# A change to a kernel

A Trainium2 kernel in Tile. Each change is traced through the code before it is run; then its result is given, and at the end why.

## The inputs

From the reference program:

~~~python
D_MODEL = 1024
BATCH = 1
SEQ = 512
DEPTH = 1
FOURIER_GROUPS = 4
FOURIER_WIDTH = D_MODEL // 2
FOURIER_GROUP_DIM = FOURIER_WIDTH // FOURIER_GROUPS
MLA_HEADS = 8
QK_NOPE_DIM = 64
QK_ROPE_DIM = 32
V_HEAD_DIM = (D_MODEL // 2) // MLA_HEADS
Q_LORA_RANK = 384
KV_LORA_RANK = 256
Q_BLOCK = 128
ROPE_THETA = 10000.0
D_FF = 2816
NORM_EPS = 1e-6
N_ADA = 9
W_IN_COLS = FOURIER_WIDTH + Q_LORA_RANK + KV_LORA_RANK + QK_ROPE_DIM + 2 * D_MODEL
SPLIT_1 = FOURIER_WIDTH
SPLIT_2 = SPLIT_1 + Q_LORA_RANK
SPLIT_3 = SPLIT_2 + KV_LORA_RANK
SPLIT_4 = SPLIT_3 + QK_ROPE_DIM
kernel_name = "hybrid_fourier_mla_macaron_adaln_encoder"
_drawn_inputs = setup_inputs
def setup_inputs(seed: int = 0) -> dict:
    key = jax.random.key(seed)
    ks = jax.random.split(key, 24)
    f32 = jnp.float32
    def w(k, shape, fan_in, gain=1.0):
        return (jax.random.normal(k, shape, f32) * (gain * fan_in ** -0.5)).astype(f32)
    def gain(k, shape):
        return 1.0 + 0.02 * jax.random.normal(k, shape, f32)
    L, D = DEPTH, D_MODEL
    x = jax.random.normal(ks[0], (BATCH, SEQ, D), f32)
    c = jax.random.normal(ks[1], (BATCH, D), f32)
    offs = jax.random.randint(ks[2], (BATCH, 1), 0, 1024, dtype=jnp.int32)
    positions = (offs + jnp.arange(SEQ, dtype=jnp.int32)[None, :]).astype(jnp.int32)
    return {
        "x": x,
        "c": c,
        "positions": positions,
        "ada_w": w(ks[3], (L, D, N_ADA * D), D, 0.2),
        "ada_b": 0.02 * jax.random.normal(ks[4], (L, N_ADA * D), f32),
        "ffn1_norm": gain(ks[5], (L, D)),
        "ffn1_w_gate": w(ks[6], (L, D, D_FF), D),
        "ffn1_w_up": w(ks[7], (L, D, D_FF), D),
        "ffn1_w_down": w(ks[8], (L, D_FF, D), D_FF),
        "mix_norm": gain(ks[9], (L, D)),
        "w_in": w(ks[10], (L, D, W_IN_COLS), D),
        "q_norm": gain(ks[11], (L, Q_LORA_RANK)),
        "w_q_up": w(ks[12], (L, Q_LORA_RANK, MLA_HEADS * (QK_NOPE_DIM + QK_ROPE_DIM)), Q_LORA_RANK),
        "kv_norm": gain(ks[13], (L, KV_LORA_RANK)),
        "w_kv_up": w(ks[14], (L, KV_LORA_RANK, MLA_HEADS * (QK_NOPE_DIM + V_HEAD_DIM)), KV_LORA_RANK),
        "w_fourier_out": w(ks[15], (L, FOURIER_WIDTH, D), FOURIER_WIDTH),
        "w_mla_out": w(ks[16], (L, MLA_HEADS * V_HEAD_DIM, D), MLA_HEADS * V_HEAD_DIM),
        "w_out": w(ks[17], (L, D, D), D),
        "ffn2_norm": gain(ks[18], (L, D)),
        "ffn2_w_gate": w(ks[19], (L, D, D_FF), D),
        "ffn2_w_up": w(ks[20], (L, D, D_FF), D),
        "ffn2_w_down": w(ks[21], (L, D_FF, D), D_FF),
        "final_norm": gain(ks[22], (D,)),
    }
def setup_inputs(seed=0):
    import zlib
    import numpy as np
    out = dict(_drawn_inputs(seed))
    spreads = {}
    factors = {'ada_b': 4.585,
     'ffn1_norm': 8.0,
     'mix_norm': 8.0,
     'q_norm': 8.0,
     'w_q_up': 8.0,
     'kv_norm': 8.0,
     'w_kv_up': 5.728,
     'w_mla_out': 5.274,
     'ffn2_norm': 64.0,
     'final_norm': 8.194}
    for name, (base, spread) in spreads.items():
        noise = np.random.default_rng([zlib.crc32(name.encode()), seed]).standard_normal(out[name].shape)
        drawn = base * np.exp(spread * noise) if base else spread * noise
        out[name] = __import__('jax').numpy.asarray(drawn.astype(out[name].dtype))
    for name, factor in factors.items():
        out[name] = (out[name] * factor).astype(out[name].dtype)
    return out
~~~

## The kernel

This version passes the check below. Lines that stand in the diff are not repeated here, as marked.

~~~python
from contextlib import ExitStack
import numpy as np
import concourse.bass as bass
import concourse.tile as tile
from concourse import mybir
from concourse.masks import make_identity
from concourse._compat import with_exitstack
F32 = mybir.dt.float32
F32R = mybir.dt.float32r
I32 = mybir.dt.int32
AF = mybir.ActivationFunctionType
ALU = mybir.AluOpType
AX = mybir.AxisListType
PSUM = bass.MemoryType.PSUM
P = 128
D = 1024
S = 512
HALF = S // 2
DFF = 2816
NF = DFF // P
NC = D // P
NADA = 9
HEADS = 8
NOPE, ROPE, VD = 64, 32, 64
QR, KVR = 384, 256
FW = 512
NG = FW // P
EPS = 1e-6
# ... lines 29 to 34 stand in the diff
    c1 = 6.28125
    c2 = float(np.float32(np.floor((two_pi - c1) * 2.0**20) / 2.0**20))
    c3 = float(np.float32(two_pi - c1 - c2 + 2.4492935982947064e-16))
    d = float(np.remainder(np.longdouble(2.0**13), np.longdouble("6.28318530717958647692528676655900577")))
    e = float(np.remainder(np.longdouble(2.0**22), np.longdouble("6.28318530717958647692528676655900577")))
    d = d - two_pi if d > np.pi else d
    e = e - two_pi if e > np.pi else e
    d1, e1 = np.round(d * 1024) / 1024, np.round(e * 1024) / 1024
    return (c1, c2, c3), (d1, d - d1), (e1, e - e1)
@with_exitstack
def encoder_layer(ctx: ExitStack, tc: tile.TileContext, a: dict):
# ... lines 46 to 59 stand in the diff
    def slot32():
        return flex.tile([P, 2, S], F32, tag="f", name=nm("g"))
    def fetch(src, n):
# ... lines 63 to 77 stand in the diff
        nc.tensor.matmul(out, lhsT=ll, rhs=rh, start=False, stop=last)
# ... lines 79 to 106 stand in the diff
        nc.vector.scalar_tensor_tensor(raw, raw, 1.0, cb, op0=ALU.mult, op1=ALU.mult,
                                       accum_out=mod[:, j:j + 1])
        nc.vector.tensor_add(mod[:, j:j + 1], mod[:, j:j + 1], cols["ada_b"][:, j:j + 1])
    def mod_of(block, c=None):
        return mod[:, block * NC:(block + 1) * NC] if c is None else mod[:, block * NC + c:block * NC + c + 1]
    G = {k: const.tile([P, NC], F32, name="G" + k) for k in ("1", "2", "3")}
    gate = {k: const.tile([P, NC], F32, name="gate" + k) for k in ("1", "3")}
    def make_G(key, norm, sc, c):
        nc.vector.scalar_tensor_tensor(G[key][:, c:c + 1], mod_of(sc, c), 1.0, cols[norm][:, c:c + 1],
# ... lines 116 to 122 stand in the diff
        nc.vector.tensor_scalar(ms[:, :nt], tot[:, :nt], 1.0 / n, EPS, op0=ALU.mult, op1=ALU.add)
        r = tmp.tile([P, 4], F32, tag="r", name=nm("r"))
        nc.gpsimd.tensor_tensor(r[:, :nt], ms[:, :nt], nhalf[:, :nt], op=ALU.pow)
# ... lines 126 to 132 stand in the diff
        def __init__(self, width):
            self.acc = tmp.tile([P, S], F32, tag="ssum", name=nm("ssum"))
            self.width, self.n = width, 0
        def add(self, src):
            w = self.width
            if self.n == 0:
                nc.scalar.activation(self.acc[:, :w], src, AF.Square)
            else:
                sq = tmp.tile([P, S], F32, tag="sq", name=nm("sq"))
# ... lines 142 to 176 stand in the diff
                for m in range(NC):
                    dh, dl = unit(wd[m, :, f0:f0 + nk, :], nk * P)
                    out = pbank()
                    for k in range(nk):
                        ks = slice(k * P, (k + 1) * P)
                        mm3(out, dh[:, ks], dl[:, ks], act[k][:, 0], act[k][:, 1], k == 0, k == nk - 1)
                    nc.vector.scalar_tensor_tensor(xs(m), out, gate[gk][:, m:m + 1], xs(m),
                                                   op0=ALU.mult, op1=ALU.add)
            else:
                units = []
                for m in range(0, NC, 2):
                    raw = wpool.tile([P, SLOT], F32, tag="raw", name=nm("raw"))
                    for j in range(2):
                        nc.sync.dma_start(raw[:, j * nk * P:(j + 1) * nk * P], wd[m + j, :, f0:f0 + nk, :])
                    units.append(split(raw, 2 * nk * P))
                for lo, hi in halves:
                    ssq = SumSq(hi - lo)
                    for m in range(NC):
                        dh, dl = units[m // 2]
                        out = pbank()
                        for k in range(nk):
                            ks = slice(((m % 2) * nk + k) * P, ((m % 2) * nk + k + 1) * P)
                            mm3(out[:, :hi - lo], dh[:, ks], dl[:, ks], act[k][:, 0, lo:hi], act[k][:, 1, lo:hi],
                                k == 0, k == nk - 1)
                        nc.vector.scalar_tensor_tensor(xs(m, lo, hi), out[:, :hi - lo], gate[gk][:, m:m + 1],
                                                       xs(m, lo, hi), op0=ALU.mult, op1=ALU.add)
                        ssq.add(xs(m, lo, hi))
                    after(lo, hi, ssq)
            f0 += nk
# ... lines 206 to 321 stand in the diff
        nc.vector.tensor_add(eo[:, :HALF], t[:, :HALF], t[:, HALF:])
        nc.vector.tensor_sub(eo[:, HALF:], t[:, :HALF], t[:, HALF:])
# ... lines 324 to 339 stand in the diff
                rs = slice(s * HALF + j * P, s * HALF + (j + 1) * P)
                mm3(p[:, j * HALF:(j + 1) * HALF], uf[g][:, 0, rs], uf[g][:, 1, rs], csh[:, :HALF], csl[:, :HALF],
# ... lines 342 to 354 stand in the diff
        pv = po.rearrange("p (s m) -> p s m", s=2)
# ... lines 356 to 443 stand in the diff
        out = pbank()
        for k in range(4):
            ks = slice(k * P, (k + 1) * P)
            mm3(out, wh[:, ks], wl[:, ks], oat[k][:, 0], oat[k][:, 1], k == 0, k == 3)
        t = tmp.tile([P, S], F32, tag="sg", name=nm("yb"))
        nc.vector.tensor_mul(t, out, gb[m // 2][:, m % 2])
        nc.gpsimd.tensor_add(t, t, ya(m))
# ... lines 451 to 457 stand in the diff
        for k in range(4):
            ks = slice(k * P, (k + 1) * P)
            mm3(out, wh[:, ks], wl[:, ks], ym[k][:, 0], ym[k][:, 1], k == 0, k == 3)
        nc.vector.scalar_tensor_tensor(xs(m), out, mod_of(G2, m), xs(m), op0=ALU.mult, op1=ALU.add)
    units = []
    for m in range(0, NC, 2):
        raw = wpool.tile([P, SLOT], F32, tag="raw", name=nm("raw"))
        for j in range(2):
            nc.sync.dma_start(raw[:, j * 4 * P:(j + 1) * 4 * P], a["wout"][m + j, :, 4:8, :])
        units.append(split(raw, SLOT))
    h3 = [slot() for _ in range(NC)]
    for lo, hi in halves:
        ssq = SumSq(hi - lo)
        for m in range(NC):
            wh, wl = units[m // 2]
            out = pbank()
            for k in range(4):
                ks = slice(((m % 2) * 4 + k) * P, ((m % 2) * 4 + k + 1) * P)
                mm3(out[:, :hi - lo], wh[:, ks], wl[:, ks], ym[4 + k][:, 0, lo:hi], ym[4 + k][:, 1, lo:hi],
                    k == 0, k == 3)
# ... lines 478 to 485 stand in the diff
        for m in range(NC):
            t = tmp.tile([P, S], F32, tag="t", name=nm("fin"))
# ... lines 488 to 494 stand in the diff
    return np.ascontiguousarray(w.reshape(k // P, P, m // P, P).transpose(2, 1, 0, 3))
def _chunks(v):
    return np.ascontiguousarray(v.reshape(-1, P).T)
def _constants():
    f32 = np.float32
    row = np.arange(P) % 64
    i = (np.arange(P) % 16).astype(f32)
    freq = (f32(1) / np.power(10000.0, (i * f32(2) / f32(ROPE)).astype(np.float64)).astype(f32)).astype(f32)
    phase = np.where(row < 32, f32(np.pi / 2), f32(0)).astype(f32)
    sgn = np.where((row >= 32) & (row < 48), f32(-1), f32(1)).astype(f32)
    smat = (np.arange(64)[:, None] % 32 == np.arange(P)[None, :] % 32).astype(f32)
    n = np.arange(P)
    ang = 2 * np.pi * ((n[:, None] * n[None, :]) % P) / P
    cs = np.concatenate([np.cos(ang), np.sin(ang)], axis=1).astype(f32)
    td = np.zeros((2, P, 4, HALF))
    for s in range(2):
        for j in range(2):
            t = j * P + np.arange(P)[:, None]
            k = 2 * np.arange(HALF)[None, :] + s
            ang = 2 * np.pi * ((t * k) % S) / S
            td[s, :, 2 * j] = np.cos(ang) / 256
            td[s, :, 2 * j + 1] = -np.sin(ang) / 256
    return freq, phase, sgn, smat, cs, td.reshape(2, P, 4 * HALF).astype(f32)
def kernel(**inputs):
    import concourse.bacc as bacc
    from concourse.bass_utils import run_bass_kernel_spmd
    v = {k: np.asarray(t) for k, t in inputs.items()}
    freq, phase, sgn, smat, cs, td = _constants()
    s1, s2, s3, s4 = FW, FW + QR, FW + QR + KVR, FW + QR + KVR + ROPE
    rot = np.arange(s3, s4)
    swap = np.concatenate([rot[16:], rot[:16]])
    rope = np.concatenate([rot, swap])
    win_cols = np.concatenate([rope, rope, np.arange(s2, s3), np.arange(s1, s2), np.arange(0, s1),
                               np.arange(s4, s4 + 2 * D)])
    q_cols, k_cols, v_cols = [], [], []
    for h in range(HEADS):
        q0, k0 = h * (NOPE + ROPE), h * (NOPE + VD)
        nope = np.arange(q0, q0 + NOPE)
        r = np.arange(q0 + NOPE, q0 + NOPE + ROPE)
        r = np.concatenate([r, r[16:], r[:16]])
        q_cols += [nope, r] if h % 2 == 0 else [r, nope]
        k_cols.append(np.arange(k0, k0 + NOPE))
        v_cols.append(np.arange(k0 + NOPE, k0 + NOPE + VD))
    q_cols, k_cols, v_cols = map(np.concatenate, (q_cols, k_cols, v_cols))
    small = np.concatenate([
        _chunks(v["ada_b"][0]), _chunks(v["ffn1_norm"][0]), _chunks(v["mix_norm"][0]), _chunks(v["ffn2_norm"][0]),
        _chunks(v["final_norm"]), _chunks(v["q_norm"][0]), _chunks(v["kv_norm"][0]),
        freq[:, None], phase[:, None], sgn[:, None]], axis=1)
    arrays = {
        "small": small,
        "c": v["c"],
        "positions": v["positions"],
        "xT": v["x"][0].T,
# ... lines 548 to 553 stand in the diff
        "wv": v["w_kv_up"][0][:, v_cols].reshape(2, P, HEADS * VD).transpose(1, 0, 2),
        "wfo": _units(v["w_fourier_out"][0]),
        "wmo": _units(v["w_mla_out"][0]),
        "wout": _units(v["w_out"][0]),
        "smat": smat, "cs": cs, "td": td,
    }
    arrays = {f"in_{k}": np.ascontiguousarray(t) for k, t in arrays.items()}
    nc = bacc.Bacc("TRN2", target_bir_lowering=False, num_devices=1)
    args = {}
    for k, t in arrays.items():
        args[k[3:]] = nc.dram_tensor(k, t.shape, mybir.dt.from_np(t.dtype), kind="ExternalInput").ap()
    args["out"] = nc.dram_tensor("out_y", (D, S), F32, kind="ExternalOutput").ap()
    args["xd"] = nc.dram_tensor("x_kept", (NC // 2, P, 2, S), F32, kind="Internal").ap()
    with tile.TileContext(nc) as tc:
        encoder_layer(tc, args)
    r = run_bass_kernel_spmd(nc, [arrays], core_ids=[0])
    return np.ascontiguousarray(np.asarray(r.results[0]["out_y"]).T)[None]
~~~

## The check

Each version is built for the chip and then run in the instruction-level simulator with its race detector on. The run must end, and the outputs must be finite and agree with the reference within bounds. A version can fail by a data race, a semaphore race, a deadlock, NaN or inf, wrong values, a read of memory that it has not written, or a refusal by the build. The simulator fills memory that was never written with NaN and refuses most reads of bytes that still belong to an earlier tile. Tile gives a tile its slot at its first write; tiles of one tag take their slots in the order in which the code first writes them, while other ready work may be reordered; a deadlock over slots is found when the kernel is built. The race detector takes semaphore waits and drains, with what follows from them, as order. Queue order serves between TensorE's matmuls and transposes, except in the row-tile case below; on another engine it does not order a compute instruction's write after an earlier compute instruction's read, whatever the distance. It also counts as data races, when nothing orders them, two engines on one PSUM bank and 32-partition quadrant, reads included; two matmuls from different row tiles of one tiling mode into one bank and quadrant; and two Pool instructions in which different Q7 cores both read or both write the same 16 partitions, the cores being counted from each operand's start partition. A wait on an engine's compute instruction covers its earlier compute instructions. Most reads of SBUF or PSUM bytes last written under another tensor's name are refused, padding included.

## Change 1, to the kernel above

~~~diff
--- before.py
+++ after.py
@@ -29,6 +29,8 @@
 SM_SCALE = float((NOPE + ROPE) ** -0.5)
 PARTS = (6, 6, 6, 4)
 SLOT = 1024
+NSLOT = 31
+LEAD = 3
 SH1, SC1, G1, SH2, SC2, G2, SH3, SC3, G3 = range(9)
 def _two_pi_parts():
     two_pi = 6.283185307179586476925286766559
@@ -46,14 +48,14 @@
     nc = tc.nc
     const = ctx.enter_context(tc.tile_pool(name="const", bufs=1))
     wpool = ctx.enter_context(tc.tile_pool(name="wpool", bufs=4))
-    flex = ctx.enter_context(tc.tile_pool(name="flex", bufs=28))
+    flex = ctx.enter_context(tc.tile_pool(name="flex", bufs=NSLOT))
     tmp = ctx.enter_context(tc.tile_pool(name="tmp", bufs=2))
     ps = ctx.enter_context(tc.tile_pool(name="ps", bufs=4, space=PSUM))
     count = [0]
     def nm(base):
         count[0] += 1
         return f"{base}_{count[0]}"
-    def pbank(tag="mm", bufs=4):
+    def pbank(tag="mm", bufs=6):
         return ps.tile([P, S], F32, tag=tag, name=nm("ps_" + tag), bufs=bufs)
     def slot():
         return flex.tile([P, 2, S], F32R, tag="f", name=nm("f"))
@@ -63,15 +65,14 @@
         raw = wpool.tile([P, SLOT], F32, tag="raw", name=nm("raw"))
         nc.sync.dma_start(raw[:, :n], src)
         return raw
-    def split(raw, n, hi=None, lo=None):
-        if hi is None:
-            hi = wpool.tile([P, SLOT], F32R, tag="hi", name=nm("hi"), bufs=5)
-            lo = wpool.tile([P, SLOT], F32R, tag="lo", name=nm("lo"), bufs=5)
+    def split(raw, n, engine=nc.vector):
+        hi = wpool.tile([P, SLOT], F32R, tag="hi", name=nm("hi"), bufs=5)
+        lo = wpool.tile([P, SLOT], F32R, tag="lo", name=nm("lo"), bufs=5)
         nc.scalar.copy(hi[:, :n], raw[:, :n])
-        nc.vector.tensor_sub(lo[:, :n], raw[:, :n], hi[:, :n].bitcast(F32))
+        engine.tensor_sub(lo[:, :n], raw[:, :n], hi[:, :n].bitcast(F32))
         return hi, lo
-    def unit(src, n):
-        return split(fetch(src, n), n)
+    def unit(src, n, engine=nc.vector):
+        return split(fetch(src, n), n, engine)
     def mm3(out, lh, ll, rh, rl, first, last):
         nc.tensor.matmul(out, lhsT=lh, rhs=rh, start=first, stop=False)
         nc.tensor.matmul(out, lhsT=lh, rhs=rl, start=False, stop=False)
@@ -79,28 +80,32 @@
     def split_to(hi, lo, src):
         nc.scalar.copy(hi, src)
         nc.vector.tensor_sub(lo, src, hi.bitcast(F32))
+    x = [slot32() for _ in range(NC // 2)]
+    def xs(c, lo=0, hi=S):
+        return x[c // 2][:, c % 2, lo:hi]
+    for i in range(NC // 2):
+        nc.sync.dma_start(x[i], a["xT"][2 * i * P:2 * (i + 1) * P, :].rearrange("(c p) t -> p c t", p=P))
     small = const.tile([P, a["small"].shape[1]], F32, name="small")
-    nc.sync.dma_start(small, a["small"])
+    nc.gpsimd.dma_start(small, a["small"])
     o = 0
     cols = {}
     for name, n in (("ada_b", 72), ("n1", 8), ("nm", 8), ("n2", 8), ("nf", 8), ("qn", 3), ("kvn", 2),
                     ("freq", 1), ("phase", 1), ("sgn", 1)):
         cols[name] = small[:, o:o + n]
         o += n
-    cb = const.tile([P, D], F32, name="cb")
+    cb = slot32().rearrange("p c t -> p (c t)")
     nc.sync.dma_start(cb, a["c"].broadcast_to([P, D]))
-    nc.scalar.activation(cb, cb, AF.Silu)
-    x = [slot32() for _ in range(NC // 2)]
-    def xs(c, lo=0, hi=S):
-        return x[c // 2][:, c % 2, lo:hi]
-    for i in range(NC // 2):
-        nc.sync.dma_start(x[i], a["xT"][2 * i * P:2 * (i + 1) * P, :].rearrange("(c p) t -> p c t", p=P))
+    smat = const.tile([64, P], F32, name="smat")
+    nc.gpsimd.dma_start(smat, a["smat"])
+    with_pos = tmp.tile([P, S], I32, tag="sg", name="pos_i")
+    nc.gpsimd.dma_start(with_pos, a["positions"].broadcast_to([P, S]))
     ident = const.tile([P, P], F32, name="ident")
     make_identity(nc, ident)
     ones = const.tile([P, P], F32, name="ones")
     nc.gpsimd.memset(ones, 1.0)
     nhalf = const.tile([P, 4], F32, name="nhalf")
     nc.gpsimd.memset(nhalf, -0.5)
+    nc.scalar.activation(cb, cb, AF.Silu)
     mod = const.tile([P, 72], F32, name="mod")
     def ada(j):
         raw = fetch(a["ada_w"][j], D)
@@ -116,7 +121,7 @@
                                        op0=ALU.add, op1=ALU.mult)
     def inv_rms(sq, n, width):
         nt = width // P
-        tot = pbank("aux", 1)
+        tot = pbank("aux", 2)
         for t in range(nt):
             nc.tensor.matmul(tot[:, t:t + 1], lhsT=sq[:, t * P:(t + 1) * P], rhs=ones[:, 0:1], start=True, stop=True)
         ms = tmp.tile([P, 4], F32, tag="ms", name=nm("ms"))
@@ -126,7 +131,7 @@
         dg = tmp.tile([P, S], F32, tag="dg", name=nm("dg"), bufs=1)
         for t in range(nt):
             nc.vector.tensor_scalar_mul(dg[:, t * P:(t + 1) * P], ident, r[:, t:t + 1])
-        R = pbank("aux2", 1)
+        R = pbank("aux", 2)
         nc.tensor.matmul(R[:, :width], lhsT=ones, rhs=dg[:, :width], start=True, stop=True)
         return R[:, :width]
     class SumSq:
@@ -142,35 +147,53 @@
                 nc.scalar.activation(sq[:, :w], src, AF.Square)
                 nc.vector.tensor_add(self.acc[:, :w], self.acc[:, :w], sq[:, :w])
             self.n += 1
+    def make_hc(h, c, lo, hi, R, key, sh):
+        w = hi - lo
+        t = tmp.tile([P, S], F32, tag="t", name=nm("t"))
+        nc.vector.scalar_tensor_tensor(t[:, :w], xs(c, lo, hi), G[key][:, c:c + 1], R, op0=ALU.mult, op1=ALU.mult)
+        nc.scalar.activation(h[c][:, 0, lo:hi], t[:, :w], AF.Identity, bias=mod_of(sh, c))
+        nc.vector.scalar_tensor_tensor(h[c][:, 1, lo:hi], t[:, :w], mod_of(sh, c), h[c][:, 0, lo:hi].bitcast(F32),
+                                       op0=ALU.add, op1=ALU.subtract)
     def make_h(h, lo, hi, ssq, key, sh):
         R = inv_rms(ssq.acc, D, hi - lo)
-        w = hi - lo
         for c in range(NC):
-            t = tmp.tile([P, S], F32, tag="t", name=nm("t"))
-            nc.vector.tensor_mul(t[:, :w], xs(c, lo, hi), R)
-            nc.scalar.activation(t[:, :w], t[:, :w], AF.Identity, bias=mod_of(sh, c), scale=G[key][:, c:c + 1])
-            split_to(h[c][:, 0, lo:hi], h[c][:, 1, lo:hi], t[:, :w])
+            make_hc(h, c, lo, hi, R, key, sh)
     halves = ((0, HALF), (HALF, S))
-    def ffn(h, wg, wu, wd, gk, background, after):
+    def ffn(h, wg, wu, wd, gk, lead, background, after):
+        def hidden(pg, pu):
+            sg = tmp.tile([P, S], F32, tag="sg", name=nm("sg"))
+            nc.scalar.activation(sg, pg, AF.Silu)
+            nc.vector.tensor_mul(sg, pu, sg)
+            s = slot()
+            split_to(s[:, 0], s[:, 1], sg)
+            return s
+        def products(f, w, out, lo, hi):
+            for c in range(NC):
+                cs = slice(c * P, (c + 1) * P)
+                mm3(out[:, lo:hi], w[0][:, cs], w[1][:, cs], h[c][:, 0, lo:hi], h[c][:, 1, lo:hi],
+                    c == 0, c == NC - 1)
         f0 = 0
         for pi, nk in enumerate(PARTS):
             act = []
-            for f in range(f0, f0 + nk):
-                gh, gl = unit(wg[f], D)
-                uh, ul = unit(wu[f], D)
+            f = f0
+            if pi == 0 and lead is not None:
+                act += [hidden(*p) for p in lead()]
+                f += LEAD
+            elif pi == 0:
+                w = [unit(t[i], D) for i in range(2) for t in (wg, wu)]
+                out = [pbank() for _ in w]
+                for lo, hi in halves:
+                    for i in range(4):
+                        products(f + i // 2, w[i], out[i], lo, hi)
+                for i in range(2):
+                    act.append(hidden(*out[2 * i:2 * i + 2]))
+                f += 2
+            for f in range(f, f0 + nk):
+                g, u = unit(wg[f], D), unit(wu[f], D)
                 pg, pu = pbank(), pbank()
-                for lo, hi in (halves if f == 0 else ((0, S),)):
-                    for w_h, w_l, out in ((gh, gl, pg), (uh, ul, pu)):
-                        for c in range(NC):
-                            cs = slice(c * P, (c + 1) * P)
-                            mm3(out[:, lo:hi], w_h[:, cs], w_l[:, cs], h[c][:, 0, lo:hi], h[c][:, 1, lo:hi],
-                                c == 0, c == NC - 1)
-                sg = tmp.tile([P, S], F32, tag="sg", name=nm("sg"))
-                nc.scalar.activation(sg, pg, AF.Silu)
-                nc.vector.tensor_mul(sg, pu, sg)
-                s = slot()
-                split_to(s[:, 0], s[:, 1], sg)
-                act.append(s)
+                products(f, g, pg, 0, S)
+                products(f, u, pu, 0, S)
+                act.append(hidden(pg, pu))
                 background()
             last = pi == len(PARTS) - 1
             if not last:
@@ -206,116 +229,133 @@
     ssq = SumSq(S)
     for c in range(NC):
         ssq.add(xs(c))
-    for c in range(NC):
-        ada(SC1 * NC + c)
-        ada(SH1 * NC + c)
-        make_G("1", "n1", SC1, c)
     h1 = [slot() for _ in range(NC)]
-    make_h(h1, 0, S, ssq, "1", SH1)
-    todo = [G1 * NC + c for c in range(NC)] + [b * NC + c for c in range(NC) for b in (SC2, SH2)] + \
-        [b * NC + c for b in (G2, SC3, SH3, G3) for c in range(NC)]
-    done = [0]
-    def background(n=2):
-        for _ in range(n):
-            if done[0] == len(todo):
-                return
-            j = todo[done[0]]
-            ada(j)
-            done[0] += 1
-            b, c = divmod(j, NC)
+    R1 = inv_rms(ssq.acc, D, S)
+    def lead():
+        out = [pbank() for _ in range(2 * LEAD)]
+        for c in range(NC):
+            ada(SC1 * NC + c)
+            ada(SH1 * NC + c)
+            raw = fetch(a["lead"][c], 2 * LEAD * P)
+            make_G("1", "n1", SC1, c)
+            make_hc(h1, c, 0, S, R1, "1", SH1)
+            wh, wl = split(raw, 2 * LEAD * P, engine=nc.gpsimd)
+            for i in range(2 * LEAD):
+                ms = slice(i * P, (i + 1) * P)
+                mm3(out[i], wh[:, ms], wl[:, ms], h1[c][:, 0], h1[c][:, 1], c == 0, c == NC - 1)
+        return [out[2 * i:2 * i + 2] for i in range(LEAD)]
+    half_pair = slot32()
+    tq = [half_pair[:, 0], half_pair[:, 1]]
+    table = const.tile([P, S], F32, name="table")
+    def rope_tables():
+        (c1, c2, c3), (d1, d2), (e1, e2) = _two_pi_parts()
+        M0, M13, M22 = 1.5 * 2.0**23, 1.5 * 2.0**36, 1.5 * 2.0**45
+        V = nc.vector
+        ang, s1, s2 = slot32(), slot32(), slot32()
+        A, B, C, E, F, H = ang[:, 0], ang[:, 1], s1[:, 0], s1[:, 1], s2[:, 0], s2[:, 1]
+        V.tensor_copy(A, with_pos)
+        V.tensor_scalar_mul(A, A, cols["freq"])
+        V.tensor_scalar(B, A, M13, M13, op0=ALU.add, op1=ALU.subtract)
+        yield
+        V.tensor_sub(A, A, B)
+        V.tensor_scalar(C, B, M22, M22, op0=ALU.add, op1=ALU.subtract)
+        V.tensor_sub(B, B, C)
+        yield
+        V.tensor_scalar_mul(E, B, d2 * 2.0**-13)
+        V.scalar_tensor_tensor(F, B, d1 * 2.0**-13, A, op0=ALU.mult, op1=ALU.add)
+        V.scalar_tensor_tensor(A, C, e1 * 2.0**-22, F, op0=ALU.mult, op1=ALU.add)
+        yield
+        V.scalar_tensor_tensor(B, C, e2 * 2.0**-22, E, op0=ALU.mult, op1=ALU.add)
+        V.tensor_scalar(C, A, float(1.0 / (2 * np.pi)), M0, op0=ALU.mult, op1=ALU.add)
+        V.tensor_scalar(E, C, M0, None, op0=ALU.subtract)
+        yield
+        V.scalar_tensor_tensor(F, E, -c1, A, op0=ALU.mult, op1=ALU.add)
+        V.scalar_tensor_tensor(A, E, -c2, F, op0=ALU.mult, op1=ALU.add)
+        V.scalar_tensor_tensor(F, E, -c3, A, op0=ALU.mult, op1=ALU.add)
+        yield
+        V.tensor_add(A, F, B)
+        V.tensor_scalar(C, A, cols["phase"], None, op0=ALU.add)
+        V.tensor_scalar(E, C, float(np.pi), float(-2 * np.pi), op0=ALU.is_gt, op1=ALU.mult)
+        yield
+        V.tensor_add(F, C, E)
+        V.tensor_scalar(H, F, 3.1415925, -3.1415925, op0=ALU.min, op1=ALU.max)
+        nc.scalar.activation(table, H, AF.Sin, scale=cols["sgn"])
+        yield
+        nc.gpsimd.memset(tq[0][0:64], SM_SCALE)
+        nc.gpsimd.memset(tq[1][64:128], SM_SCALE)
+        V.tensor_scalar_mul(tq[0][64:128], table[64:128], SM_SCALE)
+        V.tensor_scalar_mul(tq[1][0:64], table[0:64], SM_SCALE)
+        yield
+    def later_ada():
+        for b, c in [(G1, c) for c in range(NC)] + [(b, c) for c in range(NC) for b in (SC2, SH2)] + \
+                [(b, c) for b in (G2, SC3, SH3, G3) for c in range(NC)]:
+            ada(b * NC + c)
             if b in (SC2, SC3):
                 make_G("2" if b == SC2 else "3", "nm" if b == SC2 else "n2", b, c)
             if b in (G1, G3):
                 k = "1" if b == G1 else "3"
                 nc.vector.tensor_scalar_mul(gate[k][:, c:c + 1], mod_of(b, c), 0.5)
+            yield
+    ada_steps, rope_steps = later_ada(), rope_tables()
+    calls = [0]
+    def background():
+        calls[0] += 1
+        for _ in range(3 if calls[0] <= 3 else 2):
+            next(ada_steps, None)
+        if calls[0] >= 6:
+            next(rope_steps, None)
     h2 = [slot() for _ in range(NC)]
-    ffn(h1, a["wg1"], a["wu1"], a["wd1"], "1", background,
+    ffn(h1, a["wg1"], a["wu1"], a["wd1"], "1", lead, background,
         lambda lo, hi, ssq: make_h(h2, lo, hi, ssq, "2", SH2))
     xd = a["xd"]
     for i in range(NC // 2):
-        nc.sync.dma_start(xd[i], x[i])
-    table = const.tile([P, S], F32, name="table")
-    tq = [const.tile([P, S], F32, name=f"tq{i}") for i in range(2)]
-    with_pos = tmp.tile([P, S], I32, tag="sg", name="pos_i")
-    nc.gpsimd.dma_start(with_pos, a["positions"].broadcast_to([P, S]))
-    ang = slot32()
-    s1, s2 = slot32(), slot32()
-    (c1, c2, c3), (d1, d2), (e1, e2) = _two_pi_parts()
-    M0, M13, M22 = 1.5 * 2.0**23, 1.5 * 2.0**36, 1.5 * 2.0**45
-    V = nc.vector
-    A, B = ang[:, 0], ang[:, 1]
-    C, E = s1[:, 0], s1[:, 1]
-    F, H = s2[:, 0], s2[:, 1]
-    V.tensor_copy(A, with_pos)
-    V.tensor_scalar_mul(A, A, cols["freq"])
-    V.tensor_scalar(B, A, M13, M13, op0=ALU.add, op1=ALU.subtract)
-    V.tensor_sub(A, A, B)
-    V.tensor_scalar(C, B, M22, M22, op0=ALU.add, op1=ALU.subtract)
-    V.tensor_sub(B, B, C)
-    V.tensor_scalar_mul(E, B, d2 * 2.0**-13)
-    V.scalar_tensor_tensor(F, B, d1 * 2.0**-13, A, op0=ALU.mult, op1=ALU.add)
-    V.scalar_tensor_tensor(A, C, e1 * 2.0**-22, F, op0=ALU.mult, op1=ALU.add)
-    V.scalar_tensor_tensor(B, C, e2 * 2.0**-22, E, op0=ALU.mult, op1=ALU.add)
-    V.tensor_scalar(C, A, float(1.0 / (2 * np.pi)), M0, op0=ALU.mult, op1=ALU.add)
-    V.tensor_scalar(E, C, M0, None, op0=ALU.subtract)
-    V.scalar_tensor_tensor(F, E, -c1, A, op0=ALU.mult, op1=ALU.add)
-    V.scalar_tensor_tensor(A, E, -c2, F, op0=ALU.mult, op1=ALU.add)
-    V.scalar_tensor_tensor(F, E, -c3, A, op0=ALU.mult, op1=ALU.add)
-    V.tensor_add(A, F, B)
-    V.tensor_scalar(C, A, cols["phase"], None, op0=ALU.add)
-    V.tensor_scalar(E, C, float(np.pi), float(-2 * np.pi), op0=ALU.is_gt, op1=ALU.mult)
-    V.tensor_add(F, C, E)
-    V.tensor_scalar(H, F, 3.1415925, -3.1415925, op0=ALU.min, op1=ALU.max)
-    nc.scalar.activation(table, H, AF.Sin, scale=cols["sgn"])
-    V.tensor_scalar_mul(tq[0][64:128], table[64:128], SM_SCALE)
-    V.tensor_scalar_mul(tq[1][0:64], table[0:64], SM_SCALE)
-    nc.gpsimd.memset(tq[0][0:64], SM_SCALE)
-    nc.gpsimd.memset(tq[1][64:128], SM_SCALE)
-    smat = const.tile([64, P], F32, name="smat")
-    nc.sync.dma_start(smat, a["smat"])
-    chunk_i = [0]
-    def in_chunk(first=False):
-        wh, wl = unit(a["win"][chunk_i[0]], D)
-        chunk_i[0] += 1
-        out = pbank()
-        for lo, hi in (halves if first else ((0, S),)):
-            for c in range(NC):
-                cs = slice(c * P, (c + 1) * P)
-                mm3(out[:, lo:hi], wh[:, cs], wl[:, cs], h2[c][:, 0, lo:hi], h2[c][:, 1, lo:hi], c == 0, c == NC - 1)
+        nc.gpsimd.dma_start(xd[i], x[i])
+    def in_weights(i):
+        return unit(a["win"][i], D)
+    def in_products(w, out, lo, hi):
+        for c in range(NC):
+            cs = slice(c * P, (c + 1) * P)
+            mm3(out[:, lo:hi], w[0][:, cs], w[1][:, cs], h2[c][:, 0, lo:hi], h2[c][:, 1, lo:hi], c == 0, c == NC - 1)
+    def in_chunk(i):
+        w, out = in_weights(i), pbank()
+        in_products(w, out, 0, S)
         return out
-    KH = [const.tile([P, S], F32R, name=f"KH{i}") for i in range(2)]
-    KL = [const.tile([P, S], F32R, name=f"KL{i}") for i in range(2)]
-    pk = in_chunk(True)
+    I_KV, I_Q, I_U, I_GA, I_GB = 1, 3, 6, 10, 18
+    w4 = [in_weights(i) for i in range(4)]
+    o4 = [pbank() for _ in w4]
+    for lo, hi in halves:
+        for w, out in zip(w4, o4):
+            in_products(w, out, lo, hi)
+    K = [slot() for _ in range(2)]
     kt = tmp.tile([P, S], F32, tag="sg", name="kt")
-    nc.vector.tensor_mul(kt[0:64], pk[0:64], table[0:64])
-    pkr = pbank()
-    nc.tensor.matmul(pkr, lhsT=smat, rhs=kt[0:64], start=True, stop=True)
-    split_to(KH[0][64:128], KL[0][64:128], pkr[64:128])
-    split_to(KH[1][0:64], KL[1][0:64], pkr[0:64])
-    def latent(n, rank, norm):
-        raw = []
-        sq = SumSq(S)
-        for i in range(n):
-            p = in_chunk()
-            t = slot32()
-            nc.scalar.copy(t[:, 0], p)
-            sq.add(t[:, 0])
-            raw.append(t)
+    nc.vector.tensor_mul(kt[0:64], o4[0][0:64], table[0:64])
+    lat = []
+    kv_sq, q_sq = SumSq(S), SumSq(S)
+    def keep(p, sq):
+        t = slot32()
+        nc.scalar.copy(t[:, 0], p)
+        sq.add(t[:, 0])
+        lat.append(t)
+    keep(o4[1], kv_sq)
+    keep(o4[2], kv_sq)
+    keep(o4[3], q_sq)
+    keep(in_chunk(I_Q + 1), q_sq)
+    def latent(ts, sq, rank, norm):
         R = inv_rms(sq.acc, rank, S)
-        out = []
-        for i in range(n):
-            t = raw[i]
+        for i, t in enumerate(ts):
             nc.vector.scalar_tensor_tensor(t[:, 1], t[:, 0], cols[norm][:, i:i + 1], R, op0=ALU.mult, op1=ALU.mult)
             s = slot()
             split_to(s[:, 0], s[:, 1], t[:, 1])
-            out.append(s)
-        return out
-    kvl = latent(KVR // P, KVR, "kvn")
-    ql = latent(QR // P, QR, "qn")
-    background(4)
+            yield s
+    pkr = pbank()
+    nc.tensor.matmul(pkr, lhsT=smat, rhs=kt[0:64], start=True, stop=True)
+    split_to(K[0][64:128, 0], K[0][64:128, 1], pkr[64:128])
+    split_to(K[1][0:64, 0], K[1][0:64, 1], pkr[0:64])
+    kvl = list(latent(lat[:2], kv_sq, KVR, "kvn"))
+    keep(in_chunk(I_Q + 2), q_sq)
     uf = []
-    for g in range(NG):
-        p = in_chunk()
+    def fourier_in(g):
+        p = in_chunk(I_U + g)
         t = tmp.tile([P, S], F32, tag="sg", name=nm("u"))
         nc.scalar.copy(t, p)
         eo = tmp.tile([P, S], F32, tag="sg", name=nm("eo"))
@@ -324,16 +364,24 @@
         s = slot()
         split_to(s[:, 0], s[:, 1], eo)
         uf.append(s)
-        background(2)
+        next(ada_steps, None)
+    fourier_in(0)
+    ql = list(latent(lat[2:], q_sq, QR, "qn"))
+    for g in range(1, NG):
+        fourier_in(g)
+    ga = [slot32() for _ in range(NC // 2)]
+    gb = [slot32() for _ in range(NC // 2)]
+    def gate_chunk(m):
+        p = in_chunk(I_GA + m)
+        nc.scalar.activation((ga if m < NC else gb)[m % NC // 2][:, m % 2], p, AF.Sigmoid)
+        next(ada_steps, None)
+    gate_chunk(0)
     csh, csl = unit(a["cs"], 2 * P)
-    tdh, tdl = [], []
-    for s in range(2):
-        hi_, lo_ = unit(a["td"][s], SLOT)
-        tdh.append(hi_)
-        tdl.append(lo_)
+    td = [unit(a["td"][s], SLOT) for s in range(2)]
     yf = []
     for g in range(NG):
         po = pbank()
+        abs_ = []
         for s in range(2):
             p = pbank()
             for j in range(2):
@@ -342,13 +390,16 @@
                     True, True)
             ab = slot()
             split_to(ab[:, 0], ab[:, 1], p)
+            abs_.append(ab)
+        gate_chunk(1 + g)
+        for s in range(2):
             n = 0
             for j in range(2):
                 for part in range(2):
                     rs = slice(j * HALF + part * P, j * HALF + (part + 1) * P)
                     ts_ = slice(n * HALF, (n + 1) * HALF)
-                    mm3(po[:, s * HALF:(s + 1) * HALF], ab[:, 0, rs], ab[:, 1, rs], tdh[s][:, ts_], tdl[s][:, ts_],
-                        n == 0, n == 3)
+                    mm3(po[:, s * HALF:(s + 1) * HALF], abs_[s][:, 0, rs], abs_[s][:, 1, rs],
+                        td[s][0][:, ts_], td[s][1][:, ts_], n == 0, n == 3)
                     n += 1
         y = slot()
         yv = y.rearrange("p h (m s) -> p h s m", s=2)
@@ -356,88 +407,115 @@
         nc.scalar.copy(yv[:, 0], pv)
         nc.vector.tensor_sub(yv[:, 1], pv, yv[:, 0].bitcast(F32))
         yf.append(y)
-    yacc = [slot32() for _ in range(NC // 2)]
-    def ya(c):
-        return yacc[c // 2][:, c % 2]
-    for m in range(NC):
+    for m in range(1 + NG, 2 * NC):
+        gate_chunk(m)
+    for _ in ada_steps:
+        pass
+    vw = unit(a["wv"], 2 * S)
+    v = []
+    for hv in range(2):
+        v.append([slot() for _ in range(2)])
+        for j2 in range(2):
+            p = pbank()
+            for j in range(2):
+                js = slice((2 * j2 + j) * P, (2 * j2 + j + 1) * P)
+                for k in range(2):
+                    ks = slice(k * S + hv * HALF, k * S + (hv + 1) * HALF)
+                    mm3(p[:, j * HALF:(j + 1) * HALF], kvl[k][:, 0, js], kvl[k][:, 1, js], vw[0][:, ks], vw[1][:, ks],
+                        k == 0, k == 1)
+            split_to(v[hv][j2][:, 0], v[hv][j2][:, 1], p)
+    def values(pair, j):
+        t = v[pair // 2][j // 2]
+        cs = slice((j % 2) * HALF + (pair % 2) * P, (j % 2) * HALF + (pair % 2 + 1) * P)
+        return t[:, 0, cs], t[:, 1, cs]
+    def queries(hd):
+        par, pair = hd % 2, hd // 2
+        if par == 0:
+            w = unit(a["wk"][pair], 2 * P, nc.gpsimd)
+            p = pbank()
+            for k in range(2):
+                ks = slice(k * P, (k + 1) * P)
+                mm3(p, w[0][:, ks], w[1][:, ks], kvl[k][:, 0], kvl[k][:, 1], k == 0, k == 1)
+            split_to(K[0][0:64, 0], K[0][0:64, 1], p[0:64])
+            split_to(K[1][64:128, 0], K[1][64:128, 1], p[64:128])
+        w = unit(a["wq"][hd], 3 * P, nc.gpsimd)
+        p = pbank()
+        for k in range(3):
+            ks = slice(k * P, (k + 1) * P)
+            mm3(p, w[0][:, ks], w[1][:, ks], ql[k][:, 0], ql[k][:, 1], k == 0, k == 2)
+        qt = tmp.tile([P, S], F32, tag="sg", name=nm("qt"))
+        nc.vector.tensor_mul(qt, p, tq[par])
+        q = slot()
+        split_to(q[:, 0], q[:, 1], qt)
+        return q
+    def weights(hd, q):
+        kh, kl = K[hd % 2][:, 0], K[hd % 2][:, 1]
+        st = tmp.tile([P, 12], F32, tag="st", name=nm("st"), bufs=3)
+        pr = [slot32() for _ in range(2)]
+        pr = [pr[c // 2][:, c % 2] for c in range(4)]
+        for c in range(4):
+            js = slice(c * P, (c + 1) * P)
+            sc = pbank()
+            mm3(sc, q[:, 0, js], q[:, 1, js], kh, kl, True, True)
+            nc.vector.tensor_reduce(st[:, c:c + 1], sc, axis=AX.X, op=ALU.max, negate=True)
+            nc.scalar.activation(pr[c], sc, AF.Exp, bias=st[:, c:c + 1], accum_out=st[:, 4 + c:5 + c])
+        nc.vector.reciprocal(st[:, 8:12], st[:, 4:8])
+        for c in range(4):
+            nc.gpsimd.tensor_scalar(pr[c], pr[c], st[:, 8 + c:9 + c], 1.0, op0=ALU.mult, op1=ALU.mult)
+        return pr
+    oat = []
+    def attend(hd, pr):
+        par, pair = hd % 2, hd // 2
+        if par == 0:
+            oat.append(slot())
+        po = pbank()
+        pts = []
+        def turned(j):
+            pp = pbank("aux", 2)
+            for c in range(4):
+                nc.tensor.transpose(pp[:, c * P:(c + 1) * P], pr[c][:, j * P:(j + 1) * P], ident)
+            s = slot()
+            split_to(s[:, 0], s[:, 1], pp)
+            pts.append(s)
+        def product(j):
+            vh, vl = values(pair, j)
+            mm3(po, vh, vl, pts[j][:, 0], pts[j][:, 1], j == 0, j == 3)
+        turned(0)
+        for j in range(1, 4):
+            turned(j)
+            product(j - 1)
+        product(3)
+        rows = slice(par * 64, par * 64 + 64)
+        split_to(oat[pair][rows, 0], oat[pair][rows, 1], po[rows])
+    def fourier_out(m):
         wh, wl = unit(a["wfo"][m], NG * P)
         out = pbank()
         for k in range(NG):
             ks = slice(k * P, (k + 1) * P)
             mm3(out, wh[:, ks], wl[:, ks], yf[k][:, 0], yf[k][:, 1], k == 0, k == NG - 1)
-        nc.scalar.copy(ya(m), out)
-    for m in range(NC):
-        p = in_chunk()
-        t = tmp.tile([P, S], F32, tag="sg", name=nm("ga"))
-        nc.scalar.activation(t, p, AF.Sigmoid)
-        nc.vector.tensor_mul(ya(m), ya(m), t)
-        background(2)
-    gb = [slot32() for _ in range(NC // 2)]
-    for m in range(NC):
-        p = in_chunk()
-        nc.scalar.activation(gb[m // 2][:, m % 2], p, AF.Sigmoid)
-        background(2)
-    vh, vl = [], []
-    vw = unit(a["wv"], 2 * S)
-    for j in range(4):
-        js = slice(j * P, (j + 1) * P)
-        p = pbank()
-        for k in range(2):
-            ks = slice(k * S, (k + 1) * S)
-            mm3(p, kvl[k][:, 0, js], kvl[k][:, 1, js], vw[0][:, ks], vw[1][:, ks], k == 0, k == 1)
-        s = slot()
-        split_to(s[:, 0], s[:, 1], p)
-        vh.append(s[:, 0])
-        vl.append(s[:, 1])
-    oat = []
+        nc.vector.tensor_mul(ga[m // 2][:, m % 2], out, ga[m // 2][:, m % 2])
+    def ya(m):
+        return ga[m // 2][:, m % 2]
+    for m in range(4):
+        fourier_out(m)
+    q_next = queries(0)
+    fourier_out(4)
+    fourier_out(5)
+    p_next = weights(0, q_next)
+    q_next = queries(1)
+    fourier_out(6)
+    fourier_out(7)
     for hd in range(HEADS):
-        par, pair = hd % 2, hd // 2
-        wq = unit(a["wq"][hd], 3 * P)
-        p = pbank()
-        for k in range(3):
-            ks = slice(k * P, (k + 1) * P)
-            mm3(p, wq[0][:, ks], wq[1][:, ks], ql[k][:, 0], ql[k][:, 1], k == 0, k == 2)
-        qt = tmp.tile([P, S], F32, tag="sg", name=nm("qt"))
-        nc.vector.tensor_mul(qt, p, tq[par])
-        q = slot()
-        split_to(q[:, 0], q[:, 1], qt)
-        if par == 0:
-            wk = unit(a["wk"][pair], 2 * P)
-            p = pbank()
-            for k in range(2):
-                ks = slice(k * P, (k + 1) * P)
-                mm3(p, wk[0][:, ks], wk[1][:, ks], kvl[k][:, 0], kvl[k][:, 1], k == 0, k == 1)
-            split_to(KH[0][0:64], KL[0][0:64], p[0:64])
-            split_to(KH[1][64:128], KL[1][64:128], p[64:128])
-            oat.append(slot())
-        pt = []
-        for c in range(4):
-            js = slice(c * P, (c + 1) * P)
-            sc = pbank("mm")
-            mm3(sc, q[:, 0, js], q[:, 1, js], KH[par], KL[par], True, True)
-            st = tmp.tile([P, 4], F32, tag="st", name=nm("st"), bufs=8)
-            nc.vector.reduce_max(st[:, 0:1], sc, axis=AX.X)
-            nc.vector.tensor_scalar_mul(st[:, 1:2], st[:, 0:1], -1.0)
-            pr = flex.tile([P, S], F32, tag="f", name=nm("p"))
-            nc.scalar.activation(pr, sc, AF.Exp, bias=st[:, 1:2], accum_out=st[:, 2:3])
-            nc.vector.reciprocal(st[:, 3:4], st[:, 2:3])
-            nc.gpsimd.tensor_scalar(pr, pr, st[:, 3:4], 1.0, op0=ALU.mult, op1=ALU.mult)
-            pt.append(pr)
-        po = pbank()
-        for j in range(4):
-            pp = pbank("pt", 2)
-            for c in range(4):
-                nc.tensor.transpose(pp[:, c * P:(c + 1) * P], pt[c][:, j * P:(j + 1) * P], ident)
-            s = slot()
-            split_to(s[:, 0], s[:, 1], pp)
-            vs = slice(pair * P, (pair + 1) * P)
-            mm3(po, vh[j][:, vs], vl[j][:, vs], s[:, 0], s[:, 1], j == 0, j == 3)
-        rows = slice(par * 64, par * 64 + 64)
-        split_to(oat[pair][rows, 0], oat[pair][rows, 1], po[rows])
+        p_now = p_next
+        if hd + 1 < HEADS:
+            p_next = weights(hd + 1, q_next)
+        if hd + 2 < HEADS:
+            q_next = queries(hd + 2)
+        attend(hd, p_now)
     x2 = [slot32() for _ in range(NC // 2)]
     x[:] = x2
     for i in range(NC // 2):
-        nc.sync.dma_start(x[i], xd[i])
+        nc.gpsimd.dma_start(x[i], xd[i])
     ym = []
     for m in range(NC):
         wh, wl = unit(a["wmo"][m], 4 * P)
@@ -451,7 +529,6 @@
         s = slot()
         split_to(s[:, 0], s[:, 1], t)
         ym.append(s)
-        background(2)
     for m in range(NC):
         wh, wl = unit(a["wout"][m, :, 0:4, :], 4 * P)
         out = pbank()
@@ -478,8 +555,6 @@
             nc.vector.scalar_tensor_tensor(xs(m, lo, hi), out[:, :hi - lo], mod_of(G2, m), xs(m, lo, hi),
                                            op0=ALU.mult, op1=ALU.add)
             ssq.add(xs(m, lo, hi))
-        if lo == 0:
-            background(64)
         make_h(h3, lo, hi, ssq, "3", SH3)
     def final(lo, hi, ssq):
         R = inv_rms(ssq.acc, D, hi - lo)
@@ -488,7 +563,7 @@
             nc.vector.scalar_tensor_tensor(t[:, :hi - lo], xs(m, lo, hi), cols["nf"][:, m:m + 1], R,
                                            op0=ALU.mult, op1=ALU.mult)
             nc.sync.dma_start(a["out"][m * P:(m + 1) * P, lo:hi], t[:, :hi - lo])
-    ffn(h3, a["wg2"], a["wu2"], a["wd2"], "3", lambda: None, final)
+    ffn(h3, a["wg2"], a["wu2"], a["wd2"], "3", None, lambda: None, final)
 def _units(w, cols=None):
     w = w if cols is None else w[:, cols]
     k, m = w.shape
@@ -548,6 +623,8 @@
         "ada_w": v["ada_w"][0].T.reshape(NADA * NC, P, D),
         "wg1": _units(v["ffn1_w_gate"][0]), "wu1": _units(v["ffn1_w_up"][0]), "wd1": _units(v["ffn1_w_down"][0]),
         "wg2": _units(v["ffn2_w_gate"][0]), "wu2": _units(v["ffn2_w_up"][0]), "wd2": _units(v["ffn2_w_down"][0]),
+        "lead": np.concatenate([v[f"ffn1_w_{k}"][0][:, f * P:(f + 1) * P] for f in range(LEAD) for k in ("gate", "up")],
+                               axis=1).reshape(NC, P, 2 * LEAD * P),
         "win": _units(v["w_in"][0], win_cols),
         "wq": _units(v["w_q_up"][0], q_cols),
         "wk": _units(v["w_kv_up"][0], k_cols),
~~~

### Trace

1. Hunks in order.
 - `NSLOT = 31`, `LEAD = 3`; flex goes 28 to 31; tag mm goes 4 to 6 banks.
 - `split`/`unit` gain an `engine` argument and `split` loses `hi=None, lo=None`.
 - x loads come first, `small` moves to the gpsimd queue, `cb` becomes a flex slot, `smat` and `with_pos` load early.
 - Tags aux, aux2 and pt become aux with 2 banks.
 - `make_hc` folds the shift; `ffn` gets `lead`, `hidden`, `products`.
 - `lead()` builds h1 and six products together; rope and ada become generators; `half_pair` holds tq.
 - x is stored and reloaded on gpsimd; the input chunks are reordered; K moves to flex.
 - Gates are computed early; V is laid out in halves; attention is pipelined over heads.
 - The host adds array `lead`.

2. PSUM: mm 6 plus aux 2 is 8 banks of 8. The pt tag is gone, since `turned` uses `pbank("aux", 2)`.

3. SBUF in bytes per partition. Flex 31*4096 = 126976. wpool (4+5+5)*4096 = 57344. tmp: ssum, sq, t, sg at 4096 each, dg 2048, is 18432, plus about 320 for ms, r and st. const: small 448, smat, ident, ones 512 each, nhalf 32, mod 288, G 96, gate 64, table 2048, is 4512. Total is about 207584, against about 208 KiB. The old total was about 211700 and built, so the new one is smaller and fits.

4. Can `lead()` run out of banks? `out = [pbank() for _ in range(2 * LEAD)]` takes 6 mm banks. R1 sits in aux, and `ada` uses no PSUM. Each bank gets start only at c == 0 and stop at c == 7. The next `pbank` comes after `hidden(*p)` has read a pair. No circle.

5. Lead data: six [1024,128] blocks concatenated give [1024,768], reshaped (8,128,768), ordered gate0, up0, gate1. `out[2*i:2*i+2]` pairs gate with up. `f += LEAD` leaves f = 3, 4, 5 in part 0, so act has 6 entries for nk = 6.

6. `make_hc`: t = x*G*R with one PSUM input; hi = round(t+shift); lo = (t+shift)-hi. `ada(SC1)`, `ada(SH1)` and `make_G` precede it for each c. Values hold.

7. Do gate columns exist before part 0's down products? Three background calls at 3 steps give 9, and G1 needs 8. All calls number 3+6+6+4 = 19, giving 9+32 = 41 steps; SC2 and SH2 end at step 24, before h2. The 15 left are drained at `for _ in ada_steps`. G2, SC3, SH3 and G3 are complete before their readers.

8. Rope: calls 6 to 19 give 14 steps for 8 yields, so table and both tq are whole. tq[0] gets 0:64 from Pool and 64:128 from Vector; tq[1] the reverse. The Pool memset at partition 64 puts core 0 on partitions 64 to 79. Could another Pool write of those partitions clash, in that slot or elsewhere? In that slot the next is likely on a `pr` tile after the last `tensor_mul(qt, p, tq[par])`: Pool to Vector to ScalarE's Exp to Pool, each with a wait; elsewhere the `pow` of `inv_rms` and the Pool splits come sooner and need an order of their own. Likely ordered.

9. Does `with_pos` in tag sg (2 slots) block `hidden`? It stays live until call 6. The free pool leaves one slot, and each `sg` is released after its own `split_to`, so tiles pass through that slot singly. fourier_in, which needs two, comes after its release.

10. Flex slots in ffn1: x 4, cb 1, h1 8, act 6+6, rope 3, half_pair 1 = 29. Before the end of the gates: h2 8, cb 1, half_pair 1, K 2, kvl 2, ql 3, yf 4, ga 4, gb 4 = 29. At the last Fourier group: 17 for the first six, uf 1, ab 2, yf 4, ga 3 = 27. All within 31.

11. Attention slots: K 2, kvl 2, ql 3, v 4, ga 4, gb 4, half_pair 1 = 20. Before the loop: plus yf 4, q 1, pr 2 = 27. At hd = 4: two pr sets 4, q 1, oat 3, and two turned tiles, since `product(j - 1)` frees one per trip: 30. At hd = 6 no `queries(8)` is made, while oat is 4: even with ql and K still counted, 20+4+4+2 = 30. Suspicion of a slot deadlock closes.

12. K overwrite: `queries(hd + 2)` for an even hd writes both K tiles for the next pair. Trip 0 first traces `weights(1, q_next)`, the last read of pair 0; trip 2 first traces `weights(3)`. `queries(0)` precedes `weights(0)`, and the rope halves come from pkr and are never rewritten. The right pair is read each time.

13. V: tile v[hv][j2], columns j*256 plus (pair%2)*128, for token chunk 2*j2+j. `values` picks `v[pair // 2][j // 2]` at the same offset. Each half-bank group closes before the next starts, so clearing the bits harms nothing.

14. Softmax: st columns 0:4 hold the negated maximum, 4:8 the sums, 8:12 the reciprocals, each written before use. `negate=True` must negate the result; the Trainium skill does not say. Legality of `engine.tensor_sub` with an F32R output on Pool is likewise not stated; all operands are in SBUF from partition 0, so the PSUM ban does not touch it.

15. Weight slots (hi, lo 5): w4 holds 4, then one in_chunk; csh and two td hold 3 beside gate_chunk's; ffn2's opening holds 4. The tag raw is read out within each `split` or `ada`.

16. Chunk indices: 0 rope, 1-2 kv, 3-5 q, 6-9 u, 10-25 gates; `I_GA + m` ends at 25, and `m % NC // 2` stays in 0..3. `ya(m)` reads ga after `fourier_out(m)` multiplied it.

17. xd: stores and loads both go by gpsimd, and the Trainium skill says one queue does not order them. Tile orders each load after the store to `xd[i]` traced before it; the store's completion is also waited for when x's flex slots are reused, likely long before x2 is loaded.

18. Weighing: no certain fault. The riskiest access is the rewrite of K between heads, closed by `weights(hd + 1, q_next)` standing before `queries(hd + 2)`. The slot count peaks at 30 of 31. Remaining doubt lies in `negate=True` and the Pool subtraction. The forecast is a pass.

Verdict before the run: it passes the check (chance of passing: 80 in 100).

### Result

The version passed the check.

## Why change 1 passed

A near version read memory that it had not written, or went out of bounds:

~~~text
RuntimeError: Attempt to read data for sbuf tensor gate1_100 (id: 21) accessed memory that's uninitialized
~~~

From that version to this one:

~~~diff
--- before.py
+++ after.py
@@ -301,6 +301,6 @@
     def background():
         calls[0] += 1
-        next(ada_steps, None)
-        next(ada_steps, None)
+        for _ in range(3 if calls[0] <= 3 else 2):
+            next(ada_steps, None)
         if calls[0] >= 6:
             next(rope_steps, None)
~~~

The fragile place is the supply of `gate["1"]`. `ffn` reads `gate[gk][:, m:m + 1]` for `m` 0 to 7 in the down products of part 0. Those eight columns are written only by the first eight steps of `later_ada`, which `background()` advances. In the kernel before the change, part 0 called `background()` six times at two steps each, 12 in all. Now `f += LEAD` sends three of the six hidden chunks through `lead()`, which makes no background call. Three calls remain before the first down product.

The line `for _ in range(3 if calls[0] <= 3 else 2)` turns them into nine steps, one more than needed. The near version took two per call, so six steps: columns 0 to 5 were written and columns 6 and 7 were not. Its message names `gate1_100` as uninitialized, which is that tile. It does not name the column, so `m` equal to 6 is the likely first bad read.

The rule comes from the code and the message: Tile orders a read after the writes traced before it, and it cannot supply a write that is traced later. The rest of the supply holds. `SC2` and `SH2` end at step 24 of the 41 made inside ffn1, and `rope_tables` needs 8 of its 14 calls.

On a chip. No chip run of this version is shown, and a pass in the simulator leaves that open.

The trace in hindsight. The forecast was right, and step 7 decided it: nine steps against the eight that `G1` needs.

Step 7 has one false clause: "The 15 left are drained at `for _ in ada_steps`". The 56 steps less 41 do leave 15, but four `fourier_in` calls and the first eleven `gate_chunk` calls take them, so that loop finds nothing left.

The terms of steps 10 and 11 add up to 29, 29, 27, 27, 30 and 30, and the byte total of step 3 to 207584. The second 29 repeats the error of step 7: the last `ada` step runs in `gate_chunk(10)`, so `cb` is no longer needed when the last two `gb` tiles are first written, and the count at the end of the gates is 28.

Step 17 is partly a guess, since no printed line names which tiles reuse the slots of `x`. The pass settles the doubts of step 14 for the build and the simulator: `negate=True` and the Pool subtraction into F32R are accepted and give values within the bounds.

To carry over. When a change moves loop trips out of a loop that also advances background work, recount the steps made before the first reader of each tile that this work fills, and compare them with the columns that reader needs.
